# A change to a kernel

A Trainium2 kernel in raw Bass. Each change is traced through the code before it is run; then its result is given, and at the end why.

## The inputs

From the reference program:

~~~python
D_MODEL = 1024
BATCH = 1
SEQ = 512
DEPTH = 1
CHUNK = 64
POOL_WIDTH = 512
POOL_WINDOWS = (2, 4, 8, 16)
POOL_GROUPS = len(POOL_WINDOWS)
POOL_GROUP_DIM = POOL_WIDTH // POOL_GROUPS
MLSTM_WIDTH = 1024
MLSTM_HEADS = 4
MLSTM_HEAD_DIM = MLSTM_WIDTH // MLSTM_HEADS
CONV_WIDTH = 4
N_BRANCHES = 2
SPLITS = (POOL_WIDTH,
          POOL_WIDTH + MLSTM_WIDTH,
          POOL_WIDTH + 2 * MLSTM_WIDTH,
          POOL_WIDTH + 3 * MLSTM_WIDTH,
          POOL_WIDTH + 3 * MLSTM_WIDTH + 2 * MLSTM_HEADS)
IN_COLS = SPLITS[-1] + N_BRANCHES * D_MODEL
N_EXPERTS = 32
TOP_K = 4
D_FF = D_MODEL
SWIGLU_ALPHA = 1.702
SWIGLU_LIMIT = 7.0
EXPERT_BLOCK = 128
LN_EPS = 1e-5
DEEPNORM_ALPHA = (2.0 * DEPTH) ** 0.25
DEEPNORM_BETA = (8.0 * DEPTH) ** -0.25
kernel_name = 'hybrid_pool_mlstm_moe_encoder'
~~~

The reference program's inputs, by name, type and shape:

~~~text
x: float32 [1, 512, 1024]
ln0_g: float32 [1024]
ln0_b: float32 [1024]
w_in: float32 [1, 1024, 5640]
conv_w: float32 [1, 4, 1024]
conv_b: float32 [1, 1024]
w_q: float32 [1, 4, 256, 256]
w_k: float32 [1, 4, 256, 256]
b_if: float32 [1, 8]
mh_gain: float32 [1, 1024]
w_pool: float32 [1, 4, 128, 128]
b_pool: float32 [1, 512]
ls_pool: float32 [1, 512]
w_branch_pool: float32 [1, 512, 1024]
w_branch_mlstm: float32 [1, 1024, 1024]
w_out: float32 [1, 1024, 1024]
ln1_g: float32 [1, 1024]
ln1_b: float32 [1, 1024]
w_router: float32 [1, 1024, 32]
b_router: float32 [1, 32]
w_e1: float32 [1, 32, 1024, 2048]
b_e1: float32 [1, 32, 2048]
w_e2: float32 [1, 32, 1024, 1024]
b_e2: float32 [1, 32, 1024]
ln2_g: float32 [1, 1024]
ln2_b: float32 [1, 1024]
~~~

## The kernel

This version passes the check below. Parts that the changes do not touch are left out, as marked.

~~~python
from contextlib import ExitStack
import concourse.bass as bass
from concourse import mybir
F32 = mybir.dt.float32
U32 = mybir.dt.uint32
I32 = mybir.dt.int32
ALU = mybir.AluOpType
ACT = mybir.ActivationFunctionType
X_AXIS = mybir.AxisListType.X
P = 128
BANK = 512
def build_program(nc, A, out):
    _, S, D = A["x"].shape
    NT = S // P
    KD = D // P
    _, TAPS, MW = A["conv_w"].shape
    _, H, DH, _ = A["w_q"].shape
    _, PG, PGD, _ = A["w_pool"].shape
    PW = PG * PGD
    _, _, E = A["w_router"].shape
    FF = A["w_e2"].shape[2]
    KF = FF // P
    MC = MW // P
    CHANNEL_ROWS = (TAPS + 2) * MC + 2 * PG
    EC = DH // P
    TOPK = 4
    LN_EPS = 1e-5
    DEEP_ALPHA = 2.0 ** 0.25
    GLU_ALPHA = 1.702
    GLU_LIMIT = 7.0
    COL_P, COL_U, COL_V, COL_O = 0, PW, PW + MW, PW + 2 * MW
    COL_IF = PW + 3 * MW
    COL_G = COL_IF + 2 * H
    PANEL = 2 * P
    RING = 4
    WINDOWS = [2 ** (g + 1) for g in range(PG)]
    PAD = WINDOWS[-1]
    CPAD = TAPS - 1
    UST = S + CPAD + 1
    PST = S + PAD
    VW = DH + 1
    W_COLS = NT * S - P * NT * (NT - 1) // 2
    CAP = P
    ROUNDS = S // CAP
    N_ITER = ROUNDS * E
    NO_TOKEN = 1 << 20
    CG = 4
    TB = P // CG
    NB = CAP // TB
    HW_ = 2 * FF // CG
    YW = D // CG
# ... lines 52 to 56 left out
    x1_dram = nc.dram_tensor("x1_rows", (S, D), F32, kind="Internal").ap()
    y_dram = nc.dram_tensor("expert_rows", (S, TOPK, D), F32, kind="Internal").ap()
    y_quarters = y_dram.rearrange("t k (g n) -> (t k g) n", g=CG)
    with ExitStack() as ctx:
        def sb(name, cols, dt=F32, parts=P):
            return ctx.enter_context(nc.sbuf_tensor(name, [parts, cols], dt))
        def sem(name):
            return ctx.enter_context(nc.semaphore(name))
        X0 = sb("X0", NT * D)
        gain = sb("ln_gain", D)
        bias = sb("ln_bias", D)
        W1_COLS, W2_COLS = KD * 2 * FF, KF * D
        XT_AT = D
        B1_AT = XT_AT + KD * CAP
        B2_AT = B1_AT + 2 * FF
        HID_AT = B2_AT + D
        HID_COLS = NB * HW_ // 2
        Y_AT = HID_AT + 5 * HID_COLS
        REST_COLS = max(Y_AT + NB * YW, RING * KD * PANEL + MC * S)
# ... lines 76 to 92 left out
        stat = sb("stat", 96)
# ... lines 94 to 98 left out
        gatew = sb("gatew", NT * TOPK)
# ... lines 100 to 105 left out
        slot = sb("slot", NB, U32)
# ... lines 107 to 111 left out
        def cut(t, at, *shape):
            n = 1
            for s in shape:
                n *= s
            v = t[:, at:at + n]
            if len(shape) == 2:
                return v.rearrange("p (a b) -> p a b", a=shape[0])
            if len(shape) == 3:
                return v.rearrange("p (a b c) -> p a b c", a=shape[0], b=shape[1])
            return v
        U_AT = KD * S
        V_AT = U_AT + MC * UST
        MIX_AT = V_AT + NT * H * VW
        P_AT = MIX_AT + PG * S
        Q_AT = P_AT + PG * PST
        K_AT = Q_AT + EC * S
        QK_AT = Q_AT + PG * S
        TMP_AT = QK_AT + 2 * H * EC * DH
        SIG_O_AT = TMP_AT + W_COLS
        assert SIG_O_AT + S <= W1_COLS + W2_COLS + P and P_AT + KD * D <= TMP_AT
        UC_AT = RING * KD * PANEL
        MERGE_ROWS = 2 * KD + PG + MC
        X0v = cut(X0, 0, NT, D)
# ... lines 135 to 159 left out
        SLOTS_AT = N_ITER + 2
        FLOAT_AT = SLOTS_AT + NB * N_ITER
        SPREAD_AT = FLOAT_AT + N_ITER
        IOTA_AT = SPREAD_AT + NB * P
# ... lines 164 to 172 left out
        F_AT = 32
# ... lines 174 to 193 left out
        gate_diag = place_oh
        yg = big[:, 0:NT * TOPK * D].rearrange("p (i k n) -> p i k n", i=NT, k=TOPK)
        ps = ctx.enter_context(nc.psum_tensor("ps", [P, 8, BANK], F32))
# ... lines 197 to 238 left out
        num_read = sem("num_read")
        hn_ready = sem("hn_ready")
        hout_ready = sem("hout_ready")
        gate_done = sem("gate_done")
        gate_ready = sem("gate_ready")
        y_done = sem("y_done")
        merged_ready = sem("merged_ready")
        wo_done = sem("wo_done")
        wo_read = sem("wo_read")
        x1_ready = sem("x1_ready")
        x1_stored = sem("x1_stored")
        x1_tr = sem("x1_tr")
        x1T_ready = sem("x1T_ready")
        logits_done = sem("logits_done")
        router_exp = sem("router_exp")
        dist_ready = sem("dist_ready")
        mask_ready = sem("mask_ready")
        rank_done = sem("rank_done")
        rank_read = sem("rank_read")
        pos_ready = sem("pos_ready")
        dispatch_consts = sem("dispatch_consts")
        counted = sem("counted")
        slots_done = sem("slots_done")
        x1_scaled = sem("x1_scaled")
        fourth_added = sem("fourth_added")
        diags_ready = sem("diags_ready")
        combined = sem("combined")
        combined_read = sem("combined_read")
        slots_read = sem("slots_read")
        spread_done = sem("spread_done")
        tables_ready = sem("tables_ready")
        bias_zeroed = sem("bias_zeroed")
        iter_ready = sem("iter_ready")
        idx_ready = sem("idx_ready")
        slot_ready = sem("slot_ready")
        xg_landed = sem("xg_landed")
        w1_landed = [sem(f"w1_landed{k}") for k in range(KD)]
        w2_landed = [sem(f"w2_landed{k}") for k in range(KF // 2)]
        b1_landed = sem("b1_landed")
        b2_landed = sem("b2_landed")
        w1_used = sem("w1_used")
        w2_used = sem("w2_used")
        x_tr = sem("x_tr")
        xT_ready = sem("xT_ready")
        b1_spread = sem("b1_spread")
        b2_spread = sem("b2_spread")
        h_read = sem("h_read")
        glu_biased = sem("glu_biased")
        lin_clipped = sem("lin_clipped")
        glu_ready = sem("glu_ready")
        sig_ready = sem("sig_ready")
        lin_ready = sem("lin_ready")
        act_ready = sem("act_ready")
        act_tr = sem("act_tr")
        actT_ready = sem("actT_ready")
        y_ready = sem("y_ready")
        y_stored = sem("y_stored")
        yg_landed = [sem(f"yg_landed{i}") for i in range(NT)]
        ln2_landed = sem("ln2_landed")
        ln1_landed = sem("ln1_landed")
        out_ready = sem("out_ready")
        out_stored = sem("out_stored")
        PANELS = ([("v", COL_V + PANEL * n, n) for n in range(H)]
                  + [("p", COL_P + PANEL * n, n) for n in range(PW // PANEL)]
                  + [("u", COL_U + PANEL * n, n) for n in range(MW // PANEL)]
                  + [("o", COL_O + PANEL * n, n) for n in range(MW // PANEL)])
        V_ORDER = [NT * (h0 + h) + i for h0 in range(0, H, 2) for i in range(NT) for h in range(2)]
        order = [("v", n) for n in V_ORDER] + [("p", n) for n in range(PG)] + [("u", n) for n in range(MC)]
        order += [("qk", n) for n in range(2 * EC)]
        for h in range(H):
            order += [("qk", 2 * EC * (h + 1) + n) for n in range(2 * EC) if h + 1 < H]
            order += [("tr", EC * (h - 1) + n) for n in range(EC) if h >= 1]
            order += [("o", EC * h + n) for n in range(EC)]
        order += [("tr", EC * (H - 1) + n) for n in range(EC)]
        at = {what: n for n, what in enumerate(order)}
        PANEL_LAST = ([("v", NT * n + NT - 1) for n in range(H)] + [("p", 2 * n + 1) for n in range(PW // PANEL)]
                      + [("u", 2 * n + 1) for n in range(MW // PANEL)] + [("o", 2 * n + 1) for n in range(MW // PANEL)])
        S_AT = [(2, 0), (3, 0), (4, 0), (4, 256)]
        NORM0, NORM_H = 0, NT
        NORM1 = NORM_H + H
        NORM2 = NORM1 + NT
        W_AT = [S * j - P * j * (j - 1) // 2 for j in range(NT)]
        block = ctx.enter_context(nc.Block())
        @block.sync
        def _(sp):
            for i in range(NT):
                sp.dma_start(X0v[:, i, :], x_rows[P * i:P * (i + 1), :]).then_inc(x_landed[i], 16)
                if i == 0:
                    sp.dma_start(gain[:], A["ln0_g"].rearrange("(a d) -> a d", a=1).broadcast_to([P, D])).then_inc(ln_landed, 16)
                    sp.dma_start(bias[:], A["ln0_b"].rearrange("(a d) -> a d", a=1).broadcast_to([P, D])).then_inc(ln_landed, 16)
            for n, (_, c0, _) in enumerate(PANELS):
                if n >= RING:
# ... lines 331 to 343 left out
                if n == 3:
                    sp.wait_ge(h0_ready, NT)
                    sp.dma_start(gain[:], A["ln1_g"].broadcast_to([P, D])).then_inc(ln1_landed, 16)
                    sp.dma_start(bias[:], A["ln1_b"].broadcast_to([P, D])).then_inc(ln1_landed, 16)
                if n == 5:
                    sp.dma_start(cut(wpool, 0, PG, PGD), A["w_pool"][0].rearrange("g c d -> c g d")).then_inc(wpool_landed, 16)
# ... lines 350 to 373 left out
            sp.wait_ge(merged_ready, KD)
            def load_w1(it, e, first=False):
                for k in range(KD):
                    if not first:
                        sp.wait_ge(w1_used, KD * it - KD + k + 1)
                    elif k == KD - 1:
                        sp.wait_ge(wo_done, 2 * NT)
                    sp.dma_start(W1[:, k, :], A["w_e1"][0, e, P * k:P * (k + 1), :]).then_inc(w1_landed[k], 16)
            def load_w2(it, e, first=False):
                for k in range(KF // 2):
                    if not first:
                        sp.wait_ge(w2_used, (KF // 2) * it - KF // 2 + k + 1)
                    sp.dma_start(W2[:, k], A["w_e2"][0, e, 2 * P * k:2 * P * (k + 1), :].rearrange("(a p) n -> p a n", p=P)).then_inc(w2_landed[k], 16)
# ... lines 387 to 395 left out
            for i in range(NT):
                sp.wait_ge(out_ready, i + 1)
                sp.dma_start(out_rows[P * i:P * (i + 1), :], X0v[:, i, :]).then_inc(out_stored, 16)
            sp.wait_ge(out_stored, 16 * NT)
        @block.gpsimd
        def _(pool):
            n_step = [0]
            def step(ins):
                n_step[0] += 1
                ins.then_inc(pool_step, 1)
                pool.wait_ge(pool_step, n_step[0])
            step(nc.gpsimd.memset(ident[:], 0.0))
            step(nc.gpsimd.affine_select(out=ident[:], in_=ident[:], compare_op=ALU.not_equal, fill=1.0, base=0,
# ... lines 409 to 423 left out
            for t in range(PAD):
                nc.gpsimd.memset(inv_cnt[:, t:t + 1], 1.0 / (t + 1))
            step(nc.gpsimd.iota(iota_e[:], pattern=[[1, E]], base=0, channel_multiplier=0, allow_small_or_imprecise_dtypes=True))
            step(nc.gpsimd.iota(slot_id[:], pattern=[[TOPK * P, NT], [1, TOPK]], base=-NO_TOKEN, channel_multiplier=TOPK, allow_small_or_imprecise_dtypes=True))
            for g in range(CG):
                step(nc.gpsimd.memset(quarter[TB * g:TB * (g + 1), :], float(g)))
            nc.gpsimd.memset(stat[:, 67:68], 0.0).then_inc(consts_made, 1)
            for g in range(PG):
                pool.wait_ge(gemm_out, at[("p", g)] + 1)
                src = pT[:, g, :]
                for lvl in range(g + 1):
# ... lines 435 to 443 left out
                step(nc.gpsimd.tensor_tensor(pool_w[:, g, 0:w], pool_w[:, g, 0:w], inv_cnt[:, 0:w], ALU.mult))
                step(nc.gpsimd.tensor_scalar(pool_w[:, g, w:S], pool_w[:, g, w:S], 1.0 / w, None, ALU.mult))
                nc.gpsimd.tensor_tensor(pool_w[:, g, :], pool_w[:, g, :], pT[:, g, PAD:PST], ALU.subtract).then_inc(pooled_ready, 1)
            pool.wait_ge(pv_done, H * NT)
            step(nc.gpsimd.iota(iota_row, pattern=[[1, P]], base=0, channel_multiplier=0, allow_small_or_imprecise_dtypes=True))
            step(nc.gpsimd.memset(idx_table[:, N_ITER:N_ITER + 1], NO_TOKEN))
            step(nc.gpsimd.memset(spread, 1.0))
            sv = spread.rearrange("p (b g t) -> p b g t", b=NB, g=CG)
            nc.gpsimd.affine_select(out=sv, in_=sv, compare_op=ALU.is_equal, fill=0.0, base=0,
                                    pattern=[[-1, NB], [0, CG], [-NB, TB]], channel_multiplier=1).then_inc(dispatch_consts, 1)
            pool.wait_ge(wo_done, 2 * NT)
            nc.gpsimd.memset(rest[:, B1_AT:HID_AT], 0.0).then_inc(bias_zeroed, 1)
            step(nc.gpsimd.memset(xg, 0.0))
            pool.wait_ge(x1_stored, 16 * NT)
            pool.wait_ge(tables_ready, 1)
            def own_wait():
                pool.sem_inc(pool_mark, 1)
            def gather(it, first=False):
                if not first:
                    pool.wait_ge(x_tr, it)
                    own_wait()
                nc.gpsimd.tensor_copy(idx[:], idx_table[:, bass.ds(it, 1)]).then_inc(idx_ready, 1)
                pool.wait_ge(idx_ready, it + 1)
                own_wait()
                pool.indirect_dma_start(out=xg, out_offset=None, in_=x1_dram,
                                        in_offset=bass.IndirectOffsetOnAxis(ap=idx[:, 0:1], axis=0),
                                        bounds_check=S - 1, oob_is_err=False).then_inc(xg_landed, 16)
            def scatter(it):
                pool.wait_ge(y_ready, it + 1)
                own_wait()
                nc.gpsimd.tensor_copy(slot[:], slot_table[:, bass.ds(it * NB - NB, NB)]).then_inc(slot_ready, 1)
                pool.wait_ge(slot_ready, it)
                own_wait()
                for b in range(NB):
                    pool.indirect_dma_start(out=y_quarters, out_offset=bass.IndirectOffsetOnAxis(ap=slot[:, b:b + 1], axis=0),
                                            in_=yS[:, b, :], in_offset=None,
                                            bounds_check=S * TOPK * CG - 1, oob_is_err=False).then_inc(y_stored, 16)
            gather(0, first=True)
            pool.wait_ge(x_tr, 1)
            gather(1)
            pool.wait_ge(tables_ready, 2)
            n_it = pool.snap(pool.value_load(more_iter[0:1, 0:1], min_val=0, max_val=(ROUNDS - 1) * E) + E)
            with pool.Fori(1, n_it) as it:
                gather(it + 1)
                scatter(it)
            scatter(n_it)
            pool.wait_ge(x1_scaled, 1)
            pool.wait_ge(diags_ready, TOPK * NT)
            for i in range(NT):
                pool.wait_ge(yg_landed[i], 16)
                row = yg[:, i, TOPK - 1, :]
                step(nc.gpsimd.tensor_scalar(row, row, gatew[:, TOPK * i + TOPK - 1:TOPK * (i + 1)], None, ALU.mult))
                nc.gpsimd.tensor_tensor(X0v[:, i, :], X0v[:, i, :], row, ALU.add).then_inc(fourth_added, 1)
        @block.scalar
        def _(act):
            n_step = [0]
            def step(ins):
                n_step[0] += 1
                ins.then_inc(act_step, 1)
                act.wait_ge(act_step, n_step[0])
            def rstd(n):
                s0 = 16 * (n % 4)
                act.wait_ge(var_ready, n + 1)
                step(act.activation(stat[:, s0 + 14:s0 + 15], stat[:, s0 + 13:s0 + 14], ACT.Ln))
                act.activation(stat[:, s0 + 14:s0 + 15], stat[:, s0 + 14:s0 + 15], ACT.Exp, scale=-0.5).then_inc(rstd_ready, 1)
            def take(what, dst, func=ACT.Copy, scale=1.0):
                n = at[what]
                act.wait_ge(gemm_done, n + 1)
                act.activation(dst, ps[:, n % 2, 0:dst_cols(dst)], func, scale=scale).then_inc(gemm_out, 1)
            def dst_cols(dst):
                return dst.shape[-1]
            def take_h0T(i):
                act.wait_ge(h0_tr, i + 1)
                b = 4 + 2 * (i % 2)
                act.activation(h0T[:, :, P * i:P * (i + 1)], ps[:, b:b + 2, :].rearrange("p b (c t) -> p (b c) t", t=P), ACT.Copy).then_inc(h0T_ready, 1)
            def take_v(n):
                take(("v", V_ORDER[n]), v_sb[:, V_ORDER[n] % NT, V_ORDER[n] // NT, 0:DH])
            rstd(NORM0)
            take_h0T(0)
            rstd(NORM0 + 1)
            act.wait_ge(pads_made, 3)
            for i in range(NT):
                take_v(2 * i)
                if i + 1 < NT:
                    if i + 2 < NT:
                        rstd(NORM0 + i + 2)
                    take_h0T(i + 1)
                else:
                    act.wait_ge(chan_tr, 1)
                    act.activation(chan[:, 0:CHANNEL_ROWS], ps[:, 3, 0:CHANNEL_ROWS], ACT.Copy).then_inc(chan_ready, 1)
                take_v(2 * i + 1)
            for n in range(2 * NT, H * NT):
                take_v(n)
            act.wait_ge(if_done, 2)
            act.wait_ge(small_landed, 16 * 7)
            step(act.activation(t0_row, ps[F_AT:F_AT + H, 3, :], ACT.Abs, bias=gate_b[F_AT:F_AT + H, 1:2]))
            step(act.activation(t0_row, t0_row, ACT.Exp, scale=-1.0))
            act.activation(t0_row, t0_row, ACT.Ln, bias=1.0).then_inc(log_ready, 1)
            for g in range(PG):
                take(("p", g), pT[:, g, PAD:PST])
            act.wait_ge(tot_ready, 1)
            act.activation(em_row, em_row, ACT.Exp, scale=-1.0).then_inc(em_ready, 1)
            def silu(c):
                act.wait_ge(conv_ready, c + 1)
                act.activation(ucT[:, c, :], ucT[:, c, :], ACT.Silu).then_inc(silu_ready, 1)
# ... lines 549 to 553 left out
            def head_qk(h):
                for e in range(EC):
                    take(("qk", 2 * EC * h + e), qT[:, e, :], scale=float(DH) ** -0.5)
                for e in range(EC):
                    take(("qk", 2 * EC * h + EC + e), kT[:, e, :])
            def head_exp(h):
                for j in range(NT):
                    act.wait_ge(arg_ready, NT * h + j + 1)
                    w = wtmp[:, W_AT[j]:W_AT[j] + S - P * j]
                    act.activation(w, w, ACT.Exp, scale=-1.0).then_inc(w_ready, 1)
            def take_tr(h):
                for c in range(EC):
                    take(("tr", EC * h + c), hnT[:, EC * h + c, 0:S])
# ... lines 567 to 570 left out
            for h in range(H):
# ... lines 572 to 581 left out
                step(act.activation(rstd_all, var_all, ACT.Ln))
                act.activation(rstd_all, rstd_all, ACT.Exp, scale=-0.5).then_inc(rstd_ready, 1)
            take_tr(H - 1)
            for m in range(KD):
# ... lines 586 to 592 left out
            for i in range(NT):
                rstd(NORM1 + i)
                act.wait_ge(x1_ready, i + 1)
                act.dma_start(x1_dram[P * i:P * (i + 1), :], X0v[:, i, :]).then_inc(x1_stored, 16)
                act.wait_ge(x1_tr, i + 1)
                if i >= 2:
                    act.wait_ge(logits_done, i - 1)
                act.activation(x1T[i % 2], ps[:, 0:2, :].rearrange("p b (c t) -> p (b c) t", t=P), ACT.Copy).then_inc(x1T_ready, 1)
            act.wait_ge(dist_ready, 1)
            act.activation(gatew[:], gatew[:], ACT.Exp).then_inc(router_exp, 1)
            act.wait_ge(iter_ready, 1)
            act.dma_start(gain[:], A["ln2_g"].broadcast_to([P, D])).then_inc(ln2_landed, 16)
            act.dma_start(bias[:], A["ln2_b"].broadcast_to([P, D])).then_inc(ln2_landed, 16)
            n_it = act.snap(act.value_load(more_iter[0:1, 0:1], min_val=0, max_val=(ROUNDS - 1) * E) + E)
            def take_xT(it1):
                act.wait_ge(x_tr, it1)
                act.activation(xT.rearrange("p c b t -> p c t b"), ps[:, 6:8, :].rearrange("p a (c t b) -> p (a c) t b", t=TB, b=NB), ACT.Copy).then_inc(xT_ready, 1)
            def take_actT(it):
                act.wait_ge(act_tr, it)
                act.activation(rest[:, HID_AT + 4 * HID_COLS:Y_AT], ps[:, 6:8, :].rearrange("p b t -> p (b t)"), ACT.Copy).then_inc(actT_ready, 1)
            def glu_sigmoid(it1):
                act.wait_ge(glu_ready, it1)
                act.activation(sS, gS, ACT.Sigmoid, scale=GLU_ALPHA).then_inc(sig_ready, 1)
            def load_b1(e):
                act.dma_start(b1_raw[0:P:TB, :],
                              A["b_e1"][0, bass.ds(e, 1), :].rearrange("a (g n) -> (a g) n", g=CG)).then_inc(b1_landed, 16)
            def load_b2(e):
                act.dma_start(b2_raw[0:P:TB, :],
                              A["b_e2"][0, bass.ds(e, 1), :].rearrange("a (g n) -> (a g) n", g=CG)).then_inc(b2_landed, 16)
            act.wait_ge(bias_zeroed, 1)
            load_b1(0)
            load_b2(0)
            take_xT(1)
            act.wait_ge(b1_spread, 1)
            load_b1(1)
            take_xT(2)
            glu_sigmoid(1)
            act.wait_ge(x1_stored, 16 * NT)
            act.activation(X0[:], X0[:], ACT.Copy, scale=DEEP_ALPHA).then_inc(x1_scaled, 1)
            with act.Fori(1, n_it) as it:
                take_actT(it)
                take_xT(it + 2)
                glu_sigmoid(it + 1)
                act.wait_ge(b1_spread, it + 1)
                load_b1(act.snap((it + 1) % E))
                act.wait_ge(b2_spread, it)
                load_b2(act.snap(it % E))
            take_actT(n_it)
            act.wait_ge(b1_landed, n_it * 16 + 16)
            act.wait_ge(w2_used, n_it * (KF // 2))
            act.wait_ge(y_stored, n_it * (16 * NB))
            for i in range(NT):
                act.dma_start(yg[:, i], y_dram[P * i:P * (i + 1)]).then_inc(yg_landed[i], 16)
            for i in range(NT):
                rstd(NORM2 + i)
        @block.vector
        def _(dve):
            n_step = [0]
            def step(ins):
                n_step[0] += 1
                ins.then_inc(dve_step, 1)
                dve.wait_ge(dve_step, n_step[0])
            n_norm = [0]
            def piece_statistics(n, a, src):
                s0 = 16 * (n % 4)
                step(nc.vector.bn_stats(stat[:, s0 + 6 * a:s0 + 6 * a + 6], src))
            def close_statistics(n, pieces):
                s0 = 16 * (n % 4)
                step(nc.vector.bn_aggr(stat[:, s0 + 12:s0 + 14], stat[:, s0:s0 + 6 * pieces]))
                nc.vector.tensor_scalar(stat[:, s0 + 13:s0 + 14], stat[:, s0 + 13:s0 + 14], LN_EPS, None, ALU.add).then_inc(var_ready, 1)
            def statistics(n, src, width):
                pieces = max(1, width // BANK)
                w = width // pieces
                for a in range(pieces):
                    piece_statistics(n, a, src[:, w * a:w * (a + 1)])
                close_statistics(n, pieces)
            def newton(n):
                s0 = 16 * (n % 4)
                var, y, q = stat[:, s0 + 13:s0 + 14], stat[:, s0 + 14:s0 + 15], stat[:, s0 + 15:s0 + 16]
                dve.wait_ge(rstd_ready, n + 1)
                step(nc.vector.scalar_tensor_tensor(out=q, in0=y, scalar=var, in1=y, op0=ALU.mult, op1=ALU.mult))
                step(nc.vector.tensor_scalar(q, q, -0.5, 1.5, ALU.mult, ALU.add))
                step(nc.vector.tensor_tensor(y, y, q, ALU.mult))
                return y
            def layer_norm_center(n, t):
                s0 = 16 * (n % 4)
                step(nc.vector.scalar_tensor_tensor(out=t, in0=t, scalar=stat[:, s0 + 12:s0 + 13], in1=gain[:], op0=ALU.subtract, op1=ALU.mult))
            def layer_norm_scale(n, t, done):
                y = newton(n)
                nc.vector.scalar_tensor_tensor(out=t, in0=t, scalar=y, in1=bias[:], op0=ALU.mult, op1=ALU.add).then_inc(done, 1)
            for i in range(NT):
                dve.wait_ge(x_landed[i], 16)
                t = X0v[:, i, :]
                statistics(NORM0 + i, t, D)
                if i == 0:
                    dve.wait_ge(ln_landed, 32)
                layer_norm_center(NORM0 + i, t)
                layer_norm_scale(NORM0 + i, t, h0_ready)
            dve.wait_ge(if_done, 2)
            dve.wait_ge(small_landed, 16 * 7)
# ... lines 693 to 722 left out
            def head_args(h):
                dve.wait_ge(mb_done, h + 1)
                for j in range(NT):
                    if h >= 1:
                        dve.wait_ge(p_ready, NT * (h - 1) + j + 1)
                    nc.vector.tensor_scalar(wtmp[:, W_AT[j]:W_AT[j] + S - P * j], ps[:, 5, P * j:S], colv[:, j, h:h + 1], 0.0,
                                            ALU.subtract, ALU.max).then_inc(arg_ready, 1)
            def head_p(h):
                if h >= 2:
                    dve.wait_ge(pv_done, NT * (h - 1))
                dve.wait_ge(sc_done, h + 1)
                for j in range(NT):
                    dve.wait_ge(w_ready, NT * h + j + 1)
                    w = wtmp[:, W_AT[j]:W_AT[j] + S - P * j]
                    step(nc.vector.tensor_tensor(w[:, 0:P], w[:, 0:P], tri[:], ALU.mult))
                    b, c0 = S_AT[j]
                    nc.vector.tensor_tensor(Pm[h % 2][:, j, P * j:S], ps[:, b, c0:c0 + S - P * j], w, ALU.mult).then_inc(p_ready, 1)
            def head_norm(h):
                for i in range(NT):
# ... lines 742 to 747 left out
                    if h >= 1 and i == 0:
                        dve.wait_ge(gemm_done, at[("tr", EC * h - 1)] + 1)
                    nc.vector.tensor_scalar(hnv[:, i, :], acc_ps[:, 0:DH], stat[:, 65:66], None, ALU.mult).then_inc(num_read, 1)
                    dve.wait_ge(num_read, n + 1)
                    step(nc.vector.bn_stats(tile_stats[:, i, 0:6], hnv[:, i, :]))
                    step(nc.vector.bn_aggr(tile_stats[:, i, 12:14], tile_stats[:, i, 0:6]))
                nc.vector.tensor_scalar(var_all, var_all, LN_EPS, None, ALU.add).then_inc(var_ready, 1)
                dve.wait_ge(rstd_ready, NORM_H + h + 1)
                step(nc.vector.tensor_tensor(newton_all, rstd_all, rstd_all, ALU.mult))
# ... lines 757 to 762 left out
            def head_out(h):
                for c in range(EC):
                    m = EC * h + c
                    dve.wait_ge(gemm_out, at[("tr", m)] + 1)
                    dve.wait_ge(gemm_out, at[("o", m)] + 1)
                    nc.vector.scalar_tensor_tensor(out=hnT[:, m, 0:S], in0=hnT[:, m, 0:S], scalar=chan[:, r_g + m:r_g + m + 1],
                                                   in1=sig_o[c], op0=ALU.mult, op1=ALU.mult).then_inc(hout_ready, 1)
# ... lines 770 to 779 left out
            for m in range(KD):
# ... lines 781 to 784 left out
                step(nc.vector.tensor_tensor(g, g, ps[:, b:b + 2, :].rearrange("p b t -> p (b t)"), ALU.mult))
                nc.vector.tensor_tensor(mergedT[:, m, :], g[:, 0:S], g[:, BANK:BANK + S], ALU.add).then_inc(merged_ready, 1)
            topv, topiv, tf, gw = cut(top, 0, NT, 8), cut(topi, 0, NT, 8), cut(topf, 0, NT, TOPK), cut(gatew, 0, NT, TOPK)
            oh = cut(onehot, 0, NT, TOPK, E)
            experts = iota_e[:].rearrange("p (a e) -> p a e", a=1)
            def top_experts(i):
                lg = logits[:, E * i:E * (i + 1)]
                dve.wait_ge(logits_done, i + 1)
                step(nc.vector.tensor_tensor(lg, ps[:, 6, E * i:E * (i + 1)], br[:], ALU.add))
                step(nc.vector.max(topv[:, i, :], lg))
                step(nc.vector.max_index(topiv[:, i, :], topv[:, i, :], lg))
                step(nc.vector.tensor_copy(tf[:, i, :], topiv[:, i, 0:TOPK]))
                step(nc.vector.tensor_tensor(oh[:, i], experts.broadcast_to([P, TOPK, E]),
                                             tf[:, i, :].rearrange("p (k a) -> p k a", a=1).broadcast_to([P, TOPK, E]), ALU.is_equal))
                nc.vector.tensor_reduce(mask[:, E * i:E * (i + 1)].rearrange("p (e a) -> p e a", a=1), oh[:, i].rearrange("p k e -> p e k"),
                                        X_AXIS, ALU.add).then_inc(mask_ready, 1)
            def places(i):
# ... lines 802 to 817 left out
                for n in range(TOPK * i, TOPK * (i + 1)):
                    nc.vector.tensor_scalar(place_oh[:, n, :], iota_row, place[:, n:n + 1], None, ALU.is_equal).then_inc(pos_ready, 1)
                    nc.vector.tensor_scalar(iter_oh[:, n, :], iota_row, itern[:, n:n + 1], slot_id[:, n:n + 1], ALU.is_equal, ALU.mult).then_inc(pos_ready, 1)
            def layer_norm_1(i):
# ... lines 822 to 842 left out
            dve.wait_ge(slots_done, 1)
            nc.vector.tensor_scalar(slots_f, ps[:, 2, 0:N_ITER], float(NO_TOKEN), None, ALU.add).then_inc(slots_read, 1)
            dve.wait_ge(slots_read, 1)
            nc.vector.tensor_scalar(idx_table[:, 0:N_ITER], slots_f, 1.0 / TOPK, -0.375, ALU.mult, ALU.add).then_inc(tables_ready, 1)
# ... lines 847 to 869 left out
            def spread_b1(it1):
                dve.wait_ge(b1_landed, 16 * it1)
                nc.vector.memset(stat[:, 68:69], 0.0)
                nc.vector.stream_shuffle(b1_all, b1_raw, same_lane).then_inc(b1_spread, 1)
            def spread_b2(it):
                dve.wait_ge(y_ready, it)
                dve.wait_ge(b2_landed, 16 * it)
                nc.vector.memset(stat[:, 69:70], 0.0)
                nc.vector.stream_shuffle(b2_all, b2_raw, same_lane).then_inc(b2_spread, 1)
            def swiglu(it1, first=False):
                dve.wait_ge(w1_used, it1 * KD)
                dve.wait_ge(b1_spread, it1)
# ... lines 882 to 884 left out
                dve.wait_ge(glu_biased, it1)
                nc.vector.tensor_scalar(gS, gS, GLU_LIMIT, None, ALU.min).then_inc(glu_ready, 1)
                nc.vector.tensor_tensor(lS, pair[:, :, :, 1], b1_pair[:, :, :, 1], ALU.add).then_inc(h_read, 1)
                dve.wait_ge(h_read, it1)
# ... lines 889 to 895 left out
                nc.vector.tensor_tensor(aS.rearrange("p b a n -> p b (a n)"), lS, sS, ALU.mult).then_inc(act_ready, 1)
            def take_y(it, first=False):
                dve.wait_ge(w2_used, it * (KF // 2))
                dve.wait_ge(b2_spread, it)
                if not first:
                    dve.wait_ge(y_stored, 16 * NB * it - 16 * NB)
                nc.vector.tensor_tensor(yS, ps[:, 4:6, :].rearrange("p a (b n) -> p (a b) n", n=YW),
                                        b2_all.rearrange("p (a n) -> p a n", a=1).broadcast_to([P, NB, YW]), ALU.add).then_inc(y_ready, 1)
            nc.vector.memset(stat[:, 66:67], 0.0).then_inc(y_ready, 1)
            for n in range(TOPK * NT):
                i, k = n // TOPK, n % TOPK
                nc.vector.tensor_scalar(gate_diag[:, n, :], ident[:], gw[:, i, k:k + 1], None, ALU.mult).then_inc(diags_ready, 1)
            spread_b1(1)
            swiglu(1, first=True)
            spread_b2(1)
            spread_b1(2)
            swiglu(2)
            take_y(1, first=True)
            with dve.Fori(2, n_it) as it:
                spread_b1(it + 1)
                swiglu(it + 1)
                spread_b2(it)
                take_y(it)
            spread_b2(n_it)
            take_y(n_it)
            dve.wait_ge(ln2_landed, 32)
            for i in range(NT):
                t = X0v[:, i, :]
                dve.wait_ge(fourth_added, i + 1)
                for n in range(D // BANK):
                    dve.wait_ge(combined, 2 * i + n + 1)
                    half = t[:, BANK * n:BANK * (n + 1)]
                    nc.vector.tensor_tensor(half, half, ps[:, 2 * (i % 2) + n, :], ALU.add).then_inc(combined_read, 1)
                    dve.wait_ge(combined_read, 2 * i + n + 1)
                    piece_statistics(NORM2 + i, n, half)
                close_statistics(NORM2 + i, D // BANK)
                if i >= 1:
                    layer_norm_scale(NORM2 + i - 1, X0v[:, i - 1, :], out_ready)
                layer_norm_center(NORM2 + i, t)
            layer_norm_scale(NORM2 + NT - 1, X0v[:, NT - 1, :], out_ready)
        @block.tensor
        def _(pe):
            mm = nc.tensor.matmul
            pe.wait_ge(consts_made, 2)
            def bank_for(n):
                if n >= 2:
                    pe.wait_ge(gemm_out, n - 1)
                return n % 2
            def h0_transposes(i):
                pe.wait_ge(h0_ready, i + 1)
                if i >= 2:
                    pe.wait_ge(h0T_ready, i - 1)
                b = 4 + 2 * (i % 2)
                for k in range(KD):
                    last = nc.tensor.transpose(ps[:, b + k // 4, P * (k % 4):P * (k % 4 + 1)], X0v[:, i, P * k:P * (k + 1)], ident[:])
                last.then_inc(h0_tr, 1)
            def v_product(n):
                i, h = V_ORDER[n] % NT, V_ORDER[n] // NT
                pe.wait_ge(ring_landed[h], 16)
                b = bank_for(n)
                for k in range(KD):
                    last = mm(ps[:, b, 0:DH], h0T[:, k, P * i:P * (i + 1)], ring[:, h, k, :], start=(k == 0), stop=(k == KD - 1))
                last.then_inc(gemm_done, 1)
            h0_transposes(0)
# ... lines 960 to 973 left out
            for k in range(KD):
                for j in range(2):
                    last = mm(ps[F_AT * j:F_AT * j + H, 2 + j, :], wifv[:, k, H * j:H * (j + 1)], h0T[:, k, :], start=(k == 0), stop=(k == KD - 1))
                    if k == KD - 1:
                        last.then_inc(if_done, 1)
            n_out = H * NT
            for n in range(H, H + PW // PANEL + MW // PANEL):
# ... lines 981 to 988 left out
                if n == H + PW // PANEL + MW // PANEL - 1:
# ... lines 990 to 997 left out
                    for g in range(PG):
                        pe.wait_ge(pooled_ready, g + 1)
                        mm(ps[:, 4 + g, :], wpv[:, g, :], pool_w[:, g, :], start=True, stop=True).then_inc(mix_done, 1)
            def head_qk(h):
                if h == 0:
# ... lines 1003 to 1014 left out
                else:
                    pe.wait_ge(mixT_ready, PG)
                mm(ps[:, 5, :], cut(head_sel, 0, H, P)[0:H, h, :], m_row, start=True, stop=True).then_inc(mb_done, 1)
                pe.wait_ge(gemm_out, n)
                if h >= 1:
# ... lines 1020 to 1027 left out
            def head_pv(h):
                for i in range(NT):
                    n = NT * h + i
                    pe.wait_ge(p_ready, n + 1)
                    if n >= 2:
                        pe.wait_ge(num_read, n - 1)
                    for j in range(i + 1):
                        last = mm(ps[:, 6 + n % 2, 0:VW], Pm[h % 2][:, j, P * i:P * (i + 1)], v_sb[:, j, h, :], start=(j == 0), stop=(j == i))
                    last.then_inc(pv_done, 1)
            def head_tr(h):
                pe.wait_ge(hn_ready, NT * (h + 1))
                for c in range(EC):
                    b = bank_for(at[("tr", EC * h + c)])
                    for i in range(NT):
                        last = nc.tensor.transpose(ps[:, b, P * i:P * (i + 1)], hnv[:, i, P * c:P * (c + 1)], ident[:])
                    last.then_inc(gemm_done, 1)
# ... lines 1044 to 1056 left out
            def pool_product(m):
                if m == 0:
                    pe.wait_ge(mixT_ready, PG)
                    pe.wait_ge(p_ready, H * NT)
                for k in range(PG):
                    mm(ps[:, 4 if m % 2 == 0 else 0, :], merge_w[m % 2][:, 2 * KD + k, :], mixT[:, k, :], start=(k == 0), stop=(k == PG - 1))
            def mlstm_product(m):
                if m == 0:
                    pe.wait_ge(hout_ready, MC)
                for k in range(MC):
                    last = mm(ps[:, 5 if m % 2 == 0 else 1, :], merge_w[m % 2][:, 2 * KD + PG + k, :], hnT[:, k, 0:S], start=(k == 0), stop=(k == MC - 1))
                last.then_inc(y_done, 1)
# ... lines 1069 to 1095 left out
            mk = cut(mask, 0, NT, E)
            def w_out_product(i, n, logits_of=None):
                if i >= 2:
                    pe.wait_ge(wo_read, 2 * (i - 2) + n + 1)
                for k in range(KD):
                    if k == KD // 2 and logits_of is not None:
                        router_logits(logits_of)
                    if i == 0 and n == 0:
                        pe.wait_ge(merged_ready, k + 1)
                    last = mm(ps[:, 2 + 2 * (i % 2) + n, :], mergedT[:, k, P * i:P * (i + 1)], wout[:, k, BANK * n:BANK * (n + 1)], start=(k == 0), stop=(k == KD - 1))
                last.then_inc(wo_done, 1)
            def x1_transposes(i):
                pe.wait_ge(x1_ready, i + 1)
                if i >= 1:
                    pe.wait_ge(x1T_ready, i)
                for k in range(KD):
                    last = nc.tensor.transpose(ps[:, k // 4, P * (k % 4):P * (k % 4 + 1)], X0v[:, i, P * k:P * (k + 1)], ident[:])
                last.then_inc(x1_tr, 1)
            def router_logits(i):
                pe.wait_ge(x1T_ready, i + 1)
                if i >= 1:
                    pe.wait_ge(mask_ready, i)
                for k in range(KD):
                    last = mm(ps[:, 6, E * i:E * (i + 1)], x1T[i % 2][:, k, :], wrv[:, k, :], start=(k == 0), stop=(k == KD - 1))
                last.then_inc(logits_done, 1)
            def ranks(i):
                pe.wait_ge(mask_ready, i + 1)
                if i >= 1:
                    pe.wait_ge(rank_read, i)
                for j in range(i + 1):
                    last = mm(ps[:, 7, E * i:E * (i + 1)], tri_strict[:] if j == i else ones[:, 0:P], mk[:, j, :], start=(j == 0), stop=(j == i))
                last.then_inc(rank_done, 1)
            def slots(i):
                for n in range(TOPK * i, TOPK * (i + 1)):
                    pe.wait_ge(pos_ready, 2 * n + 2)
                    last = mm(ps[:, 2, 0:N_ITER], place_oh[:, n, :], iter_oh[:, n, :], start=(n == 0), stop=(n == TOPK * NT - 1))
                return last
# ... lines 1133 to 1157 left out
            def x_transposes(it1):
                pe.wait_ge(xg_landed, 16 * it1)
                for k in range(KD):
                    last = nc.tensor.transpose(ps[:, 6 + k // 4, P * (k % 4):P * (k % 4 + 1)], xg[:, P * k:P * (k + 1)], ident[:])
                last.then_inc(x_tr, 1)
            def fc1_block(b, k0, used=False):
                for k in range(k0, k0 + 2):
                    for g in range(CG):
                        last = mm(ps[TB * g:TB * (g + 1), b, :], xT[:, k, b, :], W1[:, k, HW_ * g:HW_ * (g + 1)],
                                  start=(k == 0), stop=(k == KD - 1))
                    if used:
                        last.then_inc(w1_used, 1)
            def fc1_rows(it1, blocks, k0):
                for k in range(k0, k0 + 2):
                    pe.wait_ge(w1_landed[k], 16 * it1)
                with pe.If(blocks > 2):
                    with pe.If(blocks > 3):
                        fc1_block(3, k0)
                    fc1_block(2, k0)
                with pe.If(blocks > 1):
                    fc1_block(1, k0)
                fc1_block(0, k0, used=True)
            def act_transposes(it):
                pe.wait_ge(act_ready, it)
                for b in range(NB):
                    for a in range(2):
                        last = nc.tensor.transpose(ps[:, 6 + b // 2, P * (2 * (b % 2) + a):P * (2 * (b % 2) + a + 1)], aS[:, b, a, :], ident[:])
                last.then_inc(act_tr, 1)
            def fc2_block(b, k0, k1, used=False, first=False):
                for k in range(k0, k1):
                    for g in range(CG):
                        last = mm(ps[TB * g:TB * (g + 1), 4 + b // 2, YW * (b % 2):YW * (b % 2 + 1)],
                                  aT[:, b, k % 2, TB * (k // 2):TB * (k // 2 + 1)], W2[:, k // 2, k % 2, YW * g:YW * (g + 1)],
                                  start=(first and k == 0), stop=(k == KF - 1), skip_group_check=True)
                    if used and k % 2 == 1:
                        last.then_inc(w2_used, 1)
            def fc2(it, blocks):
# ... lines 1195 to 1197 left out
                with pe.If(blocks > 2):
                    fc2_block(2, 0, 1, first=True)
                    with pe.If(blocks > 3):
                        fc2_block(3, 0, 4)
                    fc2_block(2, 1, 4)
                with pe.If(blocks > 1):
                    fc2_block(1, 0, 4)
                fc2_block(0, 1, 4, used=True)
                for kk in range(2, 4):
                    pe.wait_ge(w2_landed[kk], 16 * it)
# ... lines 1208 to 1211 left out
                with pe.If(blocks > 1):
                    fc2_block(1, 4, 8)
                fc2_block(0, 4, 8, used=True)
            def blocks_of(n):
                return pe.value_load(blocks[0:1, bass.ds(n, 1)], min_val=1, max_val=NB)
            pe.wait_ge(iter_ready, 1)
            n_it = pe.snap(pe.value_load(more_iter[0:1, 0:1], min_val=0, max_val=(ROUNDS - 1) * E) + E)
# ... lines 1219 to 1222 left out
                fc1_rows(1, first_blocks, k0)
            x_transposes(2)
            with pe.Fori(1, n_it) as it:
                blocks1 = blocks_of(it)
                blocks2 = blocks_of(it - 1)
                pe.wait_ge(xT_ready, it + 1)
                pe.wait_ge(h_read, it)
                fc1_rows(it + 1, blocks1, 0)
                act_transposes(it)
                for k0 in range(2, KD, 2):
                    fc1_rows(it + 1, blocks1, k0)
                pe.wait_ge(actT_ready, it)
                x_transposes(it + 2)
                pe.wait_ge(y_ready, it)
                fc2(it, blocks2)
            last_blocks = blocks_of(n_it - 1)
            pe.wait_ge(xT_ready, n_it + 1)
            act_transposes(n_it)
            pe.wait_ge(actT_ready, n_it)
            pe.wait_ge(y_ready, n_it)
            fc2(n_it, last_blocks)
            pe.wait_ge(diags_ready, TOPK * NT)
            pe.wait_ge(act_ready, n_it)
            for i in range(NT):
                pe.wait_ge(yg_landed[i], 16)
                for n in range(D // BANK):
                    if i >= 2:
                        pe.wait_ge(combined_read, 2 * (i - 2) + n + 1)
                    for k in range(TOPK - 1):
                        last = mm(ps[:, 2 * (i % 2) + n, :], gate_diag[:, TOPK * i + k, :], yg[:, i, k, BANK * n:BANK * (n + 1)],
                                  start=(k == 0), stop=(k == TOPK - 2))
                    last.then_inc(combined, 1)
NAMES = ["x", "ln0_g", "ln0_b", "w_in", "conv_w", "conv_b", "w_q", "w_k", "b_if", "mh_gain", "w_pool", "b_pool", "ls_pool",
         "w_branch_pool", "w_branch_mlstm", "w_out", "ln1_g", "ln1_b", "w_router", "b_router", "w_e1", "b_e1", "w_e2", "b_e2",
         "ln2_g", "ln2_b"]
def kernel(**inputs):
    import numpy as np
    import concourse.bacc as bacc
    from concourse.bass_utils import run_bass_kernel_spmd
    nc = bacc.Bacc("TRN2", target_bir_lowering=False, num_devices=1)
    arrays, aps = {}, {}
    for name in NAMES:
        a = np.ascontiguousarray(inputs[name])
        arrays[f"in_{name}"] = a
        aps[name] = nc.dram_tensor(f"in_{name}", a.shape, mybir.dt.from_np(a.dtype), kind="ExternalInput").ap()
    shape = inputs["x"].shape
    out = nc.dram_tensor("out_rows", shape, F32, kind="ExternalOutput").ap()
    build_program(nc, aps, out)
    r = run_bass_kernel_spmd(nc, [arrays], core_ids=[0])
    return r.results[0]["out_rows"]
~~~

## The check

Each version is built for the chip and then run in the instruction-level simulator with its race detector on. The run must end, and the outputs must be finite and agree with the reference within bounds. A version can fail by a data race, a semaphore race, a deadlock, NaN or inf, wrong values, a read of memory that it has not written, or a refusal by the build. The simulator fills memory that was never written with NaN and refuses most reads of bytes that still belong to an earlier tile. The race detector takes semaphore waits and drains, with what follows from them, as order. Queue order serves between TensorE's matmuls and transposes, except in the row-tile case below; on another engine it does not order a compute instruction's write after an earlier compute instruction's read, whatever the distance. It also counts as data races, when nothing orders them, two engines on one PSUM bank and 32-partition quadrant, reads included; two matmuls from different row tiles of one tiling mode into one bank and quadrant; and two Pool instructions in which different Q7 cores both read or both write the same 16 partitions, the cores being counted from each operand's start partition. A wait on an engine's compute instruction covers its earlier compute instructions. Most reads of SBUF or PSUM bytes last written under another tensor's name are refused, padding included.

## Change 1, to the kernel above

~~~diff
--- before.py
+++ after.py
@@ -260,7 +260,7 @@
         counted = sem("counted")
         slots_done = sem("slots_done")
         x1_scaled = sem("x1_scaled")
-        fourth_added = sem("fourth_added")
+        first_added = sem("first_added")
         diags_ready = sem("diags_ready")
         combined = sem("combined")
         combined_read = sem("combined_read")
@@ -293,7 +293,12 @@
         actT_ready = sem("actT_ready")
         y_ready = sem("y_ready")
         y_stored = sem("y_stored")
-        yg_landed = [sem(f"yg_landed{i}") for i in range(NT)]
+        yg_front = [sem(f"yg_front{i}") for i in range(NT)]
+        yg_back = [sem(f"yg_back{i}") for i in range(NT)]
+        var2_ready = sem("var2_ready")
+        rstd2_ready = sem("rstd2_ready")
+        centred = sem("centred")
+        scaled = sem("scaled")
         ln2_landed = sem("ln2_landed")
         ln1_landed = sem("ln1_landed")
         out_ready = sem("out_ready")
@@ -469,10 +474,10 @@
                                         in_offset=bass.IndirectOffsetOnAxis(ap=idx[:, 0:1], axis=0),
                                         bounds_check=S - 1, oob_is_err=False).then_inc(xg_landed, 16)
             def scatter(it):
-                pool.wait_ge(y_ready, it + 1)
-                own_wait()
                 nc.gpsimd.tensor_copy(slot[:], slot_table[:, bass.ds(it * NB - NB, NB)]).then_inc(slot_ready, 1)
                 pool.wait_ge(slot_ready, it)
+                own_wait()
+                pool.wait_ge(y_ready, it + 1)
                 own_wait()
                 for b in range(NB):
                     pool.indirect_dma_start(out=y_quarters, out_offset=bass.IndirectOffsetOnAxis(ap=slot[:, b:b + 1], axis=0),
@@ -489,11 +494,13 @@
             scatter(n_it)
             pool.wait_ge(x1_scaled, 1)
             pool.wait_ge(diags_ready, TOPK * NT)
+            def add_first(i):
+                pool.wait_ge(yg_front[i], 16)
+                row = yg[:, i, 0, :]
+                step(nc.gpsimd.tensor_scalar(row, row, gatew[:, TOPK * i:TOPK * i + 1], None, ALU.mult))
+                nc.gpsimd.tensor_tensor(X0v[:, i, :], X0v[:, i, :], row, ALU.add).then_inc(first_added, 1)
             for i in range(NT):
-                pool.wait_ge(yg_landed[i], 16)
-                row = yg[:, i, TOPK - 1, :]
-                step(nc.gpsimd.tensor_scalar(row, row, gatew[:, TOPK * i + TOPK - 1:TOPK * (i + 1)], None, ALU.mult))
-                nc.gpsimd.tensor_tensor(X0v[:, i, :], X0v[:, i, :], row, ALU.add).then_inc(fourth_added, 1)
+                add_first(i)
         @block.scalar
         def _(act):
             n_step = [0]
@@ -642,9 +649,17 @@
             act.wait_ge(w2_used, n_it * (KF // 2))
             act.wait_ge(y_stored, n_it * (16 * NB))
             for i in range(NT):
-                act.dma_start(yg[:, i], y_dram[P * i:P * (i + 1)]).then_inc(yg_landed[i], 16)
+                act.dma_start(yg[:, i, 0:2], y_dram[P * i:P * (i + 1), 0:2]).then_inc(yg_front[i], 16)
+                act.dma_start(yg[:, i, 2:4], y_dram[P * i:P * (i + 1), 2:4]).then_inc(yg_back[i], 16)
+            act.preload_act_table_set("natural_log_exp_and_others")
             for i in range(NT):
-                rstd(NORM2 + i)
+                s0 = 16 * i
+                act.wait_ge(var2_ready, i + 1)
+                step(act.activation(stat[:, s0 + 14:s0 + 15], stat[:, s0 + 13:s0 + 14], ACT.Ln))
+                act.activation(stat[:, s0 + 14:s0 + 15], stat[:, s0 + 14:s0 + 15], ACT.Exp, scale=-0.5).then_inc(rstd2_ready, 1)
+                if i >= 1:
+                    act.wait_ge(centred, i)
+                    act.activation(X0v[:, i - 1, :], X0v[:, i - 1, :], ACT.Copy, scale=stat[:, s0 - 2:s0 - 1]).then_inc(scaled, 1)
         @block.vector
         def _(dve):
             n_step = [0]
@@ -919,20 +934,38 @@
             spread_b2(n_it)
             take_y(n_it)
             dve.wait_ge(ln2_landed, 32)
-            for i in range(NT):
+            def norm_2_statistics(i):
                 t = X0v[:, i, :]
-                dve.wait_ge(fourth_added, i + 1)
+                s0 = 16 * i
+                dve.wait_ge(first_added, i + 1)
                 for n in range(D // BANK):
                     dve.wait_ge(combined, 2 * i + n + 1)
                     half = t[:, BANK * n:BANK * (n + 1)]
-                    nc.vector.tensor_tensor(half, half, ps[:, 2 * (i % 2) + n, :], ALU.add).then_inc(combined_read, 1)
+                    nc.vector.tensor_tensor(half, half, ps[:, 2 * i + n, :], ALU.add).then_inc(combined_read, 1)
                     dve.wait_ge(combined_read, 2 * i + n + 1)
                     piece_statistics(NORM2 + i, n, half)
-                close_statistics(NORM2 + i, D // BANK)
+                step(nc.vector.bn_aggr(stat[:, s0 + 12:s0 + 14], stat[:, s0:s0 + 12]))
+                nc.vector.tensor_scalar(stat[:, s0 + 13:s0 + 14], stat[:, s0 + 13:s0 + 14], LN_EPS, None, ALU.add).then_inc(var2_ready, 1)
+                layer_norm_center(NORM2 + i, t)
+            def norm_2_root(i):
+                s0 = 16 * i
+                var, y, q = stat[:, s0 + 13:s0 + 14], stat[:, s0 + 14:s0 + 15], stat[:, s0 + 15:s0 + 16]
+                dve.wait_ge(rstd2_ready, i + 1)
+                step(nc.vector.scalar_tensor_tensor(out=q, in0=y, scalar=var, in1=y, op0=ALU.mult, op1=ALU.mult))
+                step(nc.vector.tensor_scalar(q, q, -0.5, 1.5, ALU.mult, ALU.add))
+                nc.vector.tensor_tensor(y, y, q, ALU.mult).then_inc(centred, 1)
+                return y
+            def norm_2_bias(i):
+                dve.wait_ge(scaled, i + 1)
+                nc.vector.tensor_tensor(X0v[:, i, :], X0v[:, i, :], bias[:], ALU.add).then_inc(out_ready, 1)
+            for i in range(NT):
+                norm_2_statistics(i)
+                y = norm_2_root(i)
                 if i >= 1:
-                    layer_norm_scale(NORM2 + i - 1, X0v[:, i - 1, :], out_ready)
-                layer_norm_center(NORM2 + i, t)
-            layer_norm_scale(NORM2 + NT - 1, X0v[:, NT - 1, :], out_ready)
+                    norm_2_bias(i - 1)
+            dve.wait_ge(centred, NT)
+            nc.vector.scalar_tensor_tensor(out=X0v[:, NT - 1, :], in0=X0v[:, NT - 1, :], scalar=y, in1=bias[:],
+                                           op0=ALU.mult, op1=ALU.add).then_inc(out_ready, 1)
         @block.tensor
         def _(pe):
             mm = nc.tensor.matmul
@@ -1244,13 +1277,14 @@
             pe.wait_ge(diags_ready, TOPK * NT)
             pe.wait_ge(act_ready, n_it)
             for i in range(NT):
-                pe.wait_ge(yg_landed[i], 16)
+                pe.wait_ge(yg_front[i], 16)
                 for n in range(D // BANK):
-                    if i >= 2:
-                        pe.wait_ge(combined_read, 2 * (i - 2) + n + 1)
-                    for k in range(TOPK - 1):
-                        last = mm(ps[:, 2 * (i % 2) + n, :], gate_diag[:, TOPK * i + k, :], yg[:, i, k, BANK * n:BANK * (n + 1)],
-                                  start=(k == 0), stop=(k == TOPK - 2))
+                    mm(ps[:, 2 * i + n, :], gate_diag[:, TOPK * i + 1, :], yg[:, i, 1, BANK * n:BANK * (n + 1)], start=True, stop=False)
+                pe.wait_ge(yg_back[i], 16)
+                for n in range(D // BANK):
+                    for k in range(2, TOPK):
+                        last = mm(ps[:, 2 * i + n, :], gate_diag[:, TOPK * i + k, :], yg[:, i, k, BANK * n:BANK * (n + 1)],
+                                  start=False, stop=(k == TOPK - 1))
                     last.then_inc(combined, 1)
 NAMES = ["x", "ln0_g", "ln0_b", "w_in", "conv_w", "conv_b", "w_q", "w_k", "b_if", "mh_gain", "w_pool", "b_pool", "ls_pool",
          "w_branch_pool", "w_branch_mlstm", "w_out", "ln1_g", "ln1_b", "w_router", "b_router", "w_e1", "b_e1", "w_e2", "b_e2",
~~~

### Trace

1. The diff, hunk by hunk.
- Semaphores: `fourth_added` becomes `first_added`; `yg_landed` splits into `yg_front`, `yg_back`; `var2_ready`, `rstd2_ready`, `centred`, `scaled` are new.
- Pool `scatter`: the copy into `slot` moves ahead of `pool.wait_ge(y_ready, it + 1)`.
- Pool tail: adds expert row 0 of `yg` into `X0v`, not row 3.
- ACT tail: two DMAs per tile, a table preload, Ln/Exp on `stat`, a scaling Copy on `X0v[:, i - 1, :]`.
- DVE tail: reads `ps[:, 2 * i + n, :]`; the norm splits into statistics, root and bias.
- PE tail: banks `2 * i + n` (0..7), rows 1, 2, 3; the `combined_read` wait is removed.

Constants: NT=4, H=4, NB=4, KF//2=4, NORM2=12.

2. The `slot` copy. `scatter(it)` writes `slot[:]`, and the four indirect DMAs of `scatter(it - 1)` read `slot[:, b:b + 1]` as offsets and increment `y_stored` by 16 each. In the old order the write sat behind `y_ready >= it + 1`. `y_ready` gets 1 from the memset and 1 per `take_y`, so value it+1 is `take_y(it)`, which for it ≥ 2 waits `y_stored >= 16 * NB * it - 16 * NB`. For it=2 that is 64: all four DMAs of `scatter(1)` complete. That chain ordered the overwrite after the reads. It is now behind the copy.

3. Does another wait order it? Inside the loop, `gather(it + 1)` comes first and waits `x_tr >= it + 1`.
- `x_tr` reaches m at `x_transposes(m)`; for m ≥ 3 that is PE trip m−2, before `fc2(m − 2)`.
- PE trip j has waited `h_read >= j`, `act_ready >= j`, `actT_ready >= j`, `xT_ready >= j + 1`, `xg_landed >= 16 * (j + 2)`, and in trip j−1 `y_ready >= j - 1`.
- Pool trip it=1: no earlier scatter exists, so the copy has no reader to overtake.
- Pool trip it=2: `x_tr >= 3` is PE trip 1, which follows `swiglu(1)` only. No `y_stored` wait lies behind it; the first one is `take_y(2)`.
- Pool trip it=10: `x_tr >= 11` is PE trip 9, behind `swiglu(9)`. DVE runs `swiglu(9)` in its trip 8, after `take_y(7)`, which waits for `scatter(6)`. The copy needs `scatter(9)` finished. Three scatters short.
- `xg_landed >= 16 * (it + 1)` counts `gather(it)`, which Pool issued before `scatter(it - 1)`, so it says nothing about those scatter DMAs.
- `pool.wait_ge(idx_ready, ...)` covers a Pool `tensor_copy`, not a DMA. `own_wait` is a bare `sem_inc`.
- Last call `scatter(n_it)`: no wait at all stands between the DMAs of `scatter(n_it - 1)` and the copy.

The Trainium skill's page "DMA: Bandwidth & Descriptors" states that the ordering an author has over a DMA is its completion semaphore. The check also does not let queue order on Pool place a compute instruction's write after an earlier read. The contrast is `gather`, whose `idx` overwrite follows `x_tr >= it`, itself behind `xg_landed`. From it=2 on, the write of `slot` and the offset reads of the previous scatter are unordered: a data race on SBUF.

4. The rest of `scatter`. The DMAs still follow `y_ready >= it + 1` for `yS` and `slot_ready >= it` for the new `slot`. `slot_table` is read after `tables_ready >= 2`. These hold.

5. Semaphore count. The change removes 5 names and adds 1+8+4=13, net +8, against 256 per core; the declarations at lines 197 to 238 are left out, so no total is formed.

6. PE tail banks 4..7, newly written.
- Banks 4, 5: `take_y(n_it)` reads `ps[:, 4:6, :]`. PE tile 2 follows `yg_front[2]`; ACT issued that DMA after `y_stored >= n_it * 64`, i.e. `scatter(n_it)`, which waited `y_ready >= n_it + 1`. Ordered.
- Banks 6, 7: last ACT reads are `take_xT(n_it + 1)` and `take_actT(n_it)`; PE waited `xT_ready >= n_it + 1` and `actT_ready >= n_it`.
- Each tile owns two banks, so the removed `combined_read` wait guarded a reuse that no longer occurs.
- Accumulation: `start=True` on bank 2i, then on bank 2i+1; the Trainium skill's page "PSUM — Partial Sum Buffer" states that `first_mm` clears bits only in the bank holding the output, so k=2, 3 accumulate on each bank correctly.
- DVE reads bank 2i+n after `combined >= 2 * i + n + 1`, while PE writes only later banks.

7. `yg` rows. Pool rewrites row 0 after `yg_front[i]`; PE reads row 1 after `yg_front[i]` and rows 2, 3 after `yg_back[i]`. Bytes are disjoint, each semaphore has one DMA, and the sum covers k=0 (Pool) and k=1..3 (PE) once each.

8. `stat` indices. `piece_statistics(NORM2 + i, ...)` uses 16·((12+i) % 4) = 16i, equal to the new `s0`. ACT's scale `stat[:, s0 - 2:s0 - 1]` is column 16(i−1)+14, the `y` of tile i−1: column 14 for i=1, 46 for i=3. It is read after `centred >= i`, the final Newton write of tile i−1, a DVE instruction later than `layer_norm_center` of that tile, so `X0v[:, i - 1, :]` is covered too.

9. Progress of the tail. DVE i=0: `var2_ready`=1; ACT gives `rstd2_ready`=1; DVE gives `centred`=1. DVE i=1: `var2_ready`=2; ACT gives `rstd2_ready`=2, passes `centred >= 1`, gives `scaled`=1; `norm_2_bias(0)` gives `out_ready`=1. At i=3 `scaled`=3, `out_ready`=3, then `centred >= 4` and the last instruction gives 4. `out_ready` comes from DVE alone in tile order, so no cycle and no ambiguous count. The value is (x−mean)·gain·rstd + bias as before.

10. `act.preload_act_table_set` is a new builder call; the Trainium skill does not say how the builder treats it, though the set name is a real one holding exp and ln. A refusal here is possible, not shown.

11. Weighing. The tail changes close on their waits. The one fault established from printed lines is step 3, met in Pool trip it=2, long before the tail, and present on every schedule since no semaphore chain exists. It depends on the detector counting the offset read as part of the DMA until `y_stored`. The forecast is a data race on `slot`.

Verdict before the run: it fails with a data race (chance of passing: 14 in 100).

### Result

The version failed with a data race.

~~~text
RaceCondition: Single-core race (core 0)
WRITE(slot) without proper synchronization with prior op READ(slot) that updates y_stored to 16, but this WRITE only waited on y_stored >= 0.
Prior Instruction I-496 :  PL DMACopy out=[dt.float32@expert_rows_set:[[256, 8192], [1, 256]]] in=[dt.float32@rest_set+10240:[[12288, 128], [1, 256]], dt.uint32@slot_set:[[4, 128], [1, 1]], R[Pool_val_8191_494]] queue=qPoolDynamic mode=Copy oob_is_err=False cce_op=AluOpType.bypass single_packet=False ant_dge_precooked=False  update:S[y_stored]+=16
Current Instruction I-481 :  PL TensorCopy out=[dt.uint32@slot_set:[[4, 128], [1, 4]]] in=[dt.uint32@P1_set:R[Pool_tmp_488][[2048, 128], [1, 4]]]  update:S[slot_ready]++1
~~~

## Trying a fix

Step 3 found this: I-481 is the `tensor_copy` into `slot` in `scatter`, I-496 a `scatter` DMA reading `slot` for its offsets and raising `y_stored` by 16. The copy needs `y_stored >= 64 * (it - 1)`, while the message finds only 0 waited on.

~~~diff
--- before.py
+++ after.py
@@ -475,4 +475,6 @@
                                         bounds_check=S - 1, oob_is_err=False).then_inc(xg_landed, 16)
             def scatter(it):
+                pool.wait_ge(y_stored, 16 * NB * it - 16 * NB)
+                own_wait()
                 nc.gpsimd.tensor_copy(slot[:], slot_table[:, bass.ds(it * NB - NB, NB)]).then_inc(slot_ready, 1)
                 pool.wait_ge(slot_ready, it)
~~~

The wait covers every DMA of the earlier scatters and still lets the copy precede `y_ready`. For `it` = 1 the count is 0 and passes at once. Those DMAs are already issued, so no cycle arises, and the increments of `scatter(it)` follow the wait in Pool's program. The extra `own_wait` raises `pool_mark` further. The remaining risk is the rewritten tail, including ACT's per-partition scale and table preload. Chance of passing: 83 in 100.

The patched version passed the check.

The run confirms that waiting for `y_stored` at 64 per earlier `scatter` closes the race; the patched version was not run on a chip. It cures the fault, since all four DMAs read `slot`. The copy still precedes `y_ready`, but cannot overlap the previous scatter's DMAs; a second `slot` buffer would be another place to mend. No run tested the extra `own_wait()` alone.

## Why change 1 failed

The rule comes from the check and the message: a Pool compute instruction's write after a Pool DMA's read of its offsets needs a wait chain or an explicit drain that shows that DMA complete, and Pool queue order does not count. Before the change, `pool.wait_ge(y_ready, it + 1)` stood ahead of the copy and supplied that chain through the wait in `take_y(it)`.

Harm on a chip is unsettled and not run: the Trainium skill's page "DMA: Bandwidth & Descriptors" has Q7 cores generating the descriptors, and when they read the offsets decides it.

The trace in hindsight. One count in step 3 is false: at it=10 the copy is one scatter short, not three, because Pool's own `y_ready >= 10` wait in `scatter(9)` follows `take_y(9)`, which waits for `scatter(8)`; only the DMAs of `scatter(9)` are unordered with the copy, so the race stands. Steps 2 and 3 decided it: the lost chain through `take_y`, and the first unordered copy at it=2. The message settles step 11's doubt: the detector charges the offset read to the DMA that updates `y_stored`. Step 10 was a guess about `preload_act_table_set`; the build accepted it. Step 3's `x_tr` count and its "No `y_stored` wait lies behind it" rested partly on left-out lines of the PE prologue and `swiglu`; the message bears out the latter for it=2 and does not show `x_tr`. Step 5 formed no total. The patched version keeps the new tail, so the conclusions of steps 6 to 9 hold in the simulator. The trace named no second fault, and the run showed none.

To carry over. When the refill of an offset buffer is moved ahead of a wait, trace what that wait implied through other engines. Check that a chain still reaches the completion semaphore of the indirect DMAs that read the old offsets.
